# Attention heads processed in pairs in the mixer: scores, probability transposes and value products across TensorE, ScalarE and VectorE

A Trainium2 kernel in raw Bass, reviewed for correctness before it was run.

## The reference

~~~python
import jax, jax.numpy as jnp
from jax import lax
import numpy as np
D_MODEL = 1024
BATCH = 1
SEQ = 256
DEPTH = 2
CHUNK = 64
POOL_WIDTH = D_MODEL // 4
POOL_WINDOWS = (2, 4, 8, 16)
POOL_GROUPS = len(POOL_WINDOWS)
POOL_GROUP_DIM = POOL_WIDTH // POOL_GROUPS
CONV_WIDTH = D_MODEL // 4
CONV_KERNEL = 31
ATTN_HEADS = 8
HEAD_DIM = 64
ATTN_WIDTH = ATTN_HEADS * HEAD_DIM
N_BRANCH = 3
Q_BLOCK = 128
D_FF = 2816
N_EXPERTS = 8
TOP_K = 2
D_FF_EXPERT = 3584
EPS = 1e-6
N_DENSE = (DEPTH + 1) // 2
N_MOE = DEPTH // 2
OFF_POOL = 0
OFF_CONV = OFF_POOL + POOL_WIDTH
OFF_Q = OFF_CONV + 2 * CONV_WIDTH
OFF_K = OFF_Q + ATTN_WIDTH
OFF_V = OFF_K + ATTN_WIDTH
OFF_F = OFF_V + ATTN_WIDTH
OFF_G = OFF_F + ATTN_HEADS
IN_COLS = OFF_G + N_BRANCH * D_MODEL
kernel_name = "hybrid_pool_conv_fox_moe_trunk"
def rms_norm(x, g):
    xf = x.astype(jnp.float32)
    y = xf * lax.rsqrt(jnp.mean(xf * xf, axis=-1, keepdims=True) + EPS)
    return (y * g.astype(jnp.float32)).astype(x.dtype)
def layer_norm(x, g, b):
    xf = x.astype(jnp.float32)
    mu = jnp.mean(xf, axis=-1, keepdims=True)
    var = jnp.mean(jnp.square(xf - mu), axis=-1, keepdims=True)
    y = (xf - mu) * lax.rsqrt(var + EPS)
    return (y * g.astype(jnp.float32) + b.astype(jnp.float32)).astype(x.dtype)
def pool_mixer(p, w_group, scale):
    S = p.shape[1]
    pf = p.astype(jnp.float32)
    cs = jnp.cumsum(pf, axis=1)
    t = jnp.arange(1, S + 1, dtype=jnp.float32)
    outs = []
    for g, w in enumerate(POOL_WINDOWS):
        lo, hi = g * POOL_GROUP_DIM, (g + 1) * POOL_GROUP_DIM
        csg = cs[..., lo:hi]
        lagged = jnp.pad(csg, ((0, 0), (w, 0), (0, 0)))[:, :S]
        count = jnp.minimum(t, float(w))[None, :, None]
        pooled = (csg - lagged) / count - pf[..., lo:hi]
        outs.append(jnp.einsum('bsc,cd->bsd', pooled.astype(p.dtype), w_group[g]))
    return jnp.concatenate(outs, axis=-1) * scale
def conv_module(u, conv_w, conv_b, ln_g, ln_b):
    a, gate = jnp.split(u, 2, axis=-1)
    z = a * jax.nn.sigmoid(gate)
    z = lax.conv_general_dilated(
        z, conv_w[:, None, :].astype(z.dtype), window_strides=(1,),
        padding=[(CONV_KERNEL - 1, 0)], dimension_numbers=('NWC', 'WIO', 'NWC'),
        feature_group_count=CONV_WIDTH) + conv_b
    z = layer_norm(z, ln_g, ln_b)
    return jax.nn.silu(z)
def forgetting_attention(q, k, v, f_logit, q_g, k_g):
    B, S, H, Dh = q.shape
    q = rms_norm(q, q_g)
    k = rms_norm(k, k_g)
    logf = jax.nn.log_sigmoid(f_logit.astype(jnp.float32))
    c = jnp.transpose(jnp.cumsum(logf, axis=1), (0, 2, 1))
    nb = S // Q_BLOCK
    qb = q.reshape(B, nb, Q_BLOCK, H, Dh).transpose(1, 0, 3, 2, 4)
    cqb = c.reshape(B, H, nb, Q_BLOCK).transpose(2, 0, 1, 3)
    kpos = jnp.arange(S)
    scale = HEAD_DIM ** -0.5
    def block(args):
        qi, cqi, i = args
        s = jnp.einsum('bhqd,bshd->bhqs', qi, k, preferred_element_type=jnp.float32) * scale
        s = s + (cqi[..., None] - c[:, :, None, :])
        qpos = i * Q_BLOCK + jnp.arange(Q_BLOCK)
        s = jnp.where(kpos[None, :] <= qpos[:, None], s, -jnp.inf)
        prob = jax.nn.softmax(s, axis=-1).astype(v.dtype)
        return jnp.einsum('bhqs,bshd->bhqd', prob, v)
    o = lax.map(block, (qb, cqb, jnp.arange(nb)))
    return o.transpose(1, 0, 3, 2, 4).reshape(B, S, H * Dh)
def swiglu(h, w1, w3, w2):
    a = jnp.einsum('bsd,df->bsf', h, w1)
    b = jnp.einsum('bsd,df->bsf', h, w3)
    return jnp.einsum('bsf,fd->bsd', jax.nn.silu(a) * b, w2)
def moe_ffn(h, w_router, w1, w3, w2):
    logits = jnp.einsum('bsd,de->bse', h, w_router, preferred_element_type=jnp.float32)
    top_val, top_idx = lax.top_k(logits, TOP_K)
    top_w = jax.nn.softmax(top_val, axis=-1)
    gates = jnp.sum(jax.nn.one_hot(top_idx, N_EXPERTS, dtype=jnp.float32) * top_w[..., None], axis=-2)
    gates = gates.astype(h.dtype)
    out = jnp.zeros_like(h)
    for e in range(N_EXPERTS):
        out = out + gates[..., e:e + 1] * swiglu(h, w1[e], w3[e], w2[e])
    return out
def setup_inputs(seed: int = 0) -> dict:
    key = jax.random.key(seed)
    ks = jax.random.split(key, 32)
    L, D = DEPTH, D_MODEL
    nrm = lambda k, shape, fan_in: jax.random.normal(k, shape, jnp.float32) * (fan_in ** -0.5)
    gain = lambda k, shape: 1.0 + 0.05 * jax.random.normal(k, shape, jnp.float32)
    small = lambda k, shape: 0.02 * jax.random.normal(k, shape, jnp.float32)
    return {
        "x": jax.random.normal(ks[0], (BATCH, SEQ, D), jnp.float32),
        "g_mix": gain(ks[1], (L, D)),
        "w_in": nrm(ks[2], (L, D, IN_COLS), D),
        "b_gate": small(ks[3], (L, N_BRANCH * D)),
        "b_forget": jax.random.uniform(ks[4], (L, ATTN_HEADS), jnp.float32, 1.0, 6.0),
        "pool_w": nrm(ks[5], (L, POOL_GROUPS, POOL_GROUP_DIM, POOL_GROUP_DIM), POOL_GROUP_DIM),
        "pool_scale": gain(ks[6], (L, POOL_WIDTH)),
        "conv_w": nrm(ks[7], (L, CONV_KERNEL, CONV_WIDTH), CONV_KERNEL),
        "conv_b": small(ks[8], (L, CONV_WIDTH)),
        "conv_ln_g": gain(ks[9], (L, CONV_WIDTH)),
        "conv_ln_b": small(ks[10], (L, CONV_WIDTH)),
        "q_norm_g": gain(ks[11], (L, HEAD_DIM)),
        "k_norm_g": gain(ks[12], (L, HEAD_DIM)),
        "w_br_pool": nrm(ks[13], (L, POOL_WIDTH, D), POOL_WIDTH),
        "w_br_conv": nrm(ks[14], (L, CONV_WIDTH, D), CONV_WIDTH),
        "w_br_attn": nrm(ks[15], (L, ATTN_WIDTH, D), ATTN_WIDTH),
        "w_out": nrm(ks[16], (L, D, D), D),
        "g_ffn": gain(ks[17], (L, D)),
        "ffn_w1": nrm(ks[18], (N_DENSE, D, D_FF), D),
        "ffn_w3": nrm(ks[19], (N_DENSE, D, D_FF), D),
        "ffn_w2": nrm(ks[20], (N_DENSE, D_FF, D), D_FF),
        "router_w": nrm(ks[21], (N_MOE, D, N_EXPERTS), D),
        "exp_w1": nrm(ks[22], (N_MOE, N_EXPERTS, D, D_FF_EXPERT), D),
        "exp_w3": nrm(ks[23], (N_MOE, N_EXPERTS, D, D_FF_EXPERT), D),
        "exp_w2": nrm(ks[24], (N_MOE, N_EXPERTS, D_FF_EXPERT, D), D_FF_EXPERT),
    }
def reference(x, g_mix, w_in, b_gate, b_forget, pool_w, pool_scale, conv_w, conv_b,
              conv_ln_g, conv_ln_b, q_norm_g, k_norm_g, w_br_pool, w_br_conv, w_br_attn,
              w_out, g_ffn, ffn_w1, ffn_w3, ffn_w2, router_w, exp_w1, exp_w3, exp_w2):
    B, S, D = x.shape
    for l in range(DEPTH):
        h = rms_norm(x, g_mix[l])
        u = jnp.einsum('bsd,dc->bsc', h, w_in[l])
        y_pool = pool_mixer(u[..., OFF_POOL:OFF_CONV], pool_w[l], pool_scale[l])
        y_conv = conv_module(u[..., OFF_CONV:OFF_Q], conv_w[l], conv_b[l], conv_ln_g[l], conv_ln_b[l])
        q = u[..., OFF_Q:OFF_K].reshape(B, S, ATTN_HEADS, HEAD_DIM)
        k = u[..., OFF_K:OFF_V].reshape(B, S, ATTN_HEADS, HEAD_DIM)
        v = u[..., OFF_V:OFF_F].reshape(B, S, ATTN_HEADS, HEAD_DIM)
        f_logit = u[..., OFF_F:OFF_G] + b_forget[l]
        y_attn = forgetting_attention(q, k, v, f_logit, q_norm_g[l], k_norm_g[l])
        gates = jax.nn.sigmoid(u[..., OFF_G:] + b_gate[l]).reshape(B, S, N_BRANCH, D)
        merged = (gates[:, :, 0] * jnp.einsum('bsc,cd->bsd', y_pool, w_br_pool[l])
                  + gates[:, :, 1] * jnp.einsum('bsc,cd->bsd', y_conv, w_br_conv[l])
                  + gates[:, :, 2] * jnp.einsum('bsc,cd->bsd', y_attn, w_br_attn[l]))
        x = x + jnp.einsum('bsd,de->bse', merged, w_out[l])
        h = rms_norm(x, g_ffn[l])
        if l % 2 == 0:
            i = l // 2
            x = x + swiglu(h, ffn_w1[i], ffn_w3[i], ffn_w2[i])
        else:
            i = l // 2
            x = x + moe_ffn(h, router_w[i], exp_w1[i], exp_w3[i], exp_w2[i])
    return x
_drawn_inputs = setup_inputs
def setup_inputs(seed=0):
    import zlib
    import numpy as np
    out = dict(_drawn_inputs(seed))
    spreads = {}
    factors = {'b_gate': 2.678, 'conv_ln_b': 2.748, 'k_norm_g': 3.007}
    for name, (base, spread) in spreads.items():
        noise = np.random.default_rng([zlib.crc32(name.encode()), seed]).standard_normal(out[name].shape)
        drawn = base * np.exp(spread * noise) if base else spread * noise
        out[name] = __import__('jax').numpy.asarray(drawn.astype(out[name].dtype))
    for name, factor in factors.items():
        out[name] = (out[name] * factor).astype(out[name].dtype)
    return out
~~~

## The kernel before

This version passed the check below.

Parts that the change does not touch are left out, as marked.

~~~python
from contextlib import ExitStack
import numpy as np
import concourse.bass as bass
from concourse import mybir
F32 = mybir.dt.float32
F32R = mybir.dt.float32r
I32 = mybir.dt.int32
U32 = mybir.dt.uint32
ALU = mybir.AluOpType
ACT = mybir.ActivationFunctionType
AX_X = mybir.AxisListType.X
P = 128
D = 1024
KC = D // P
S = 256
TT = S // P
DEPTH = 2
HEADS = 8
HD = 64
WINDOWS = (2, 4, 8, 16)
TAPS = 31
PAD = TAPS - 1
CONVC = 2
OFF_POOL, OFF_CONV, OFF_Q, OFF_K, OFF_V, OFF_F, OFF_G = 0, 256, 768, 1280, 1792, 2304, 2312
D_FF = 2816
D_EXP = 3584
EXPERTS = 8
EXTRA_JOBS = 3
EPS = 1e-6
NEG = -1e30
RING = 6
PIECE = 2048
C_IDENT, C_HALVES, C_UPTO, C_ONES, C_AFTER, C_BEFORE, C_MASK, C_IOTA, C_POOL = range(9)
N_CONST = C_POOL + 3 * len(WINDOWS)
A_GMIX, A_GFFN, A_BGATE, A_PSCALE, A_CONVW, A_CONVB, A_LNG, A_LNB, A_QG, A_KG, A_BF = (
    0, 8, 16, 40, 42, 104, 106, 108, 110, 111, 112)
A_EPS, A_EPS64, A_POOLW, A_WF, A_ROUTER = 120, 121, 122, 378, 442
N_PARAM = A_ROUTER + 56 + P
SMALL = 2 * KC * 8 - 8 + P
P_V, P_CONV, P_Q, P_K, P_POOL, P_GATE, P_BRPOOL, P_BRCONV, P_BRATTN, P_OUT = 0, 2, 4, 6, 8, 9, 21, 22, 23, 25
MIX_PIECES = 29
DENSE_BLOCKS = D_FF // S
DENSE_PIECES = 3 * DENSE_BLOCKS
EXP_BLOCKS = D_EXP // 512
JOB_PIECES = 6 * EXP_BLOCKS
WIDE = 3
BASE = [0, MIX_PIECES + DENSE_PIECES]
DENSE0 = MIX_PIECES
MOE0 = BASE[1] + MIX_PIECES
UNITS = 37
ACT_UNITS = [0, 1, 3, 8] + list(range(9, 21))
DVE_UNITS = [2, 4, 5, 6, 7] + list(range(21, 37))
UNIT_PIECE = list(range(21)) + [21] * 4 + [22] * 4 + [23] * 2 + [24] * 2 + list(range(25, 29))
UNIT_BANK = [0, 1, 2, 4, 5, 0, 1, 2, 4] + [u % 3 for u in range(9, UNITS - 1)] + [1]
UNIT_BEFORE = [max((v for v in range(u) if UNIT_BANK[v] == UNIT_BANK[u]), default=None) for u in range(UNITS)]
UNIT_LAST = [u + 1 == UNITS or UNIT_PIECE[u + 1] != UNIT_PIECE[u] for u in range(UNITS)]
PARTS = UNIT_LAST.count(False)
PAIRS = EXPERTS // 2
PAIRS_MAX = (EXPERTS + EXTRA_JOBS + 1) // 2
GATHER_PARTS = ((0, 0), (0, 1), (1, 0), (1, 1), (0, 2), (0, 3), (1, 2), (1, 3))
GATHER_BANKS = (0, 5, 6, 1)
GATHER_FIRST = (0, 5, 6, 7)
COMBINE_BANKS = (5, 4, 6, 7)
XG_BANKS, X_BANKS = (4, 0, 1, 2), (3, 6, 4, 3)
GROUPS = ((0, 0), (1, 0), (0, 1), (1, 1))
TURN_BANKS = (4, 7)
TAPS_AT = {6: 6, 7: 6, 8: 1, 9: 1, 10: 2, 11: 2, 12: 6, 13: 5, 14: 5, 15: 4, 16: 5, 17: 4}
TAPS_AHEAD = {12: 2, 13: 3, 14: 2, 15: 3, 16: 3, 17: 2}
HIGH_ORDER = {0: 1, 4: 2, 5: 3, 6: 4, 2: 5, 7: 6}
LOW_ORDER = {0: 1, 4: 2, 5: 3, 6: 4, 2: 5, 7: 6}
# ... lines 71 to 82 left out
def trunk(nc, xt, consts, params, w_in, w_br_pool, w_br_conv, w_br_attn, w_out,
          ffn_w1, ffn_w3, ffn_w2, exp_w1, exp_w3, exp_w2, out):
    with ExitStack() as ctx:
        def sb(name, shape, dt=F32):
            return ctx.enter_context(nc.sbuf_tensor(name, shape, dt))
        def sem(name):
            return ctx.enter_context(nc.semaphore(name))
        bank = [ctx.enter_context(nc.psum_tensor(f"bank{i}", [P, 512], F32)) for i in range(8)]
        with ExitStack() as loaded:
            raw = [loaded.enter_context(nc.sbuf_tensor(f"raw{i}", [P, PIECE], F32)) for i in range(RING)]
# ... lines 93 to 96 left out
        with ExitStack() as normed:
            def nb(name, shape, dt=F32R):
                return normed.enter_context(nc.sbuf_tensor(name, shape, dt))
# ... lines 100 to 115 left out
        with ExitStack() as mix:
            def mb(name, shape, dt=F32):
                return mix.enter_context(nc.sbuf_tensor(name, shape, dt))
# ... lines 119 to 129 left out
            vt = mb("vt", [P, TT, 512])
            crow = mb("bias_rows", [P, 3 * P], F32R)
            maskr = mb("mask_r", [P, P], F32R)
            identr = mb("ident_r", [P, P], F32R)
            nlf = mb("neg_log_forget", [P, TT, 64])
            sel8 = mb("head_rows", [P, 8], F32R)
            prob = mb("prob", [P, 2, 384])
            probT = mb("probT", [P, 384])
        yf = cs
        attn = rt[:, S:2 * S], rinv[:, S:2 * S]
        qk = hf
        xgf = gate[:, 0:8, :]
        qsq = gate[:, 20:24, :].rearrange("p a b -> p (a b)").rearrange("p (u n) -> p u n", u=2)
        pt_ = gate[:, 18:20, :]
        pooled = gate[:, 16:18, :]
        with ExitStack() as dense_:
            def db(name, shape, dt=F32):
                return dense_.enter_context(nc.sbuf_tensor(name, shape, dt))
            db("fill_first", [P, 4240])
            gH = db("g_high", [P, 512], F32R)
            gL = db("g_low", [P, 512], F32R)
            gH2 = db("g_high_last", [P, 512], F32R)[:]
            gL2 = db("g_low_last", [P, 512], F32R)[:]
            zero = db("zero", [P, 512], F32R)
            sl = db("sl", [P, 512])
            gu = db("gu", [P, 512])
        slE = hf[:, 0:4, :].rearrange("p a b -> p (a b)")
        guE = hf[:, 4:8, :].rearrange("p a b -> p (a b)")
        sb("fill_ht", [P, 16])
        htH = sb("ht_high", [P, TT, D], F32R)
        htL = sb("ht_low", [P, TT, D], F32R)
# ... lines 161 to 206 left out
        def unit_ready(eng, l, u):
            if UNIT_LAST[u]:
                eng.wait_ge(s["used"], BASE[l] + UNIT_PIECE[u] + 1)
            else:
                eng.wait_ge(s["unit_part"], PARTS * l + UNIT_LAST[:u + 1].count(False))
        def x_ready(eng, nn, m):
            if nn == 0:
# ... lines 214 to 216 left out
            else:
                eng.wait_ge(s["unit_used_dve"], len(DVE_UNITS) * (nn // 2) + DVE_UNITS.index(33 + m) + 1)
        def load_piece(sp, c, r, src, k):
            if not (isinstance(r, int) and c < RING):
                sp.wait_ge(s["used"], num(c - RING + 1, r))
            sp.dma_start(fold(raw[c % RING][:], k), src).then_inc(raw_in[c % RING], 16)
        def split_high(act, c, r=0):
            act.wait_ge(raw_in[c % RING], r * 16 + 16 * (c // RING + 1))
            nc.scalar.activation(wh[c % RING][:], raw[c % RING][:], ACT.Copy).then_inc(s["high_done"], 1)
        def split_low(dve, c, r=0):
            dve.wait_ge(s["high_done"], num(c + 1, r))
            nc.vector.tensor_tensor(wl[c % RING][:], raw[c % RING][:], wh[c % RING][:].bitcast(F32),
                                    ALU.subtract).then_inc(s["split_done"], 1)
        def take_piece(pe, c, r=0, k=KC):
            pe.wait_ge(s["split_done"], num(c + 1, r))
            return fold(wh[c % RING][:], k), fold(wl[c % RING][:], k)
        def products(pe, dst, terms, start=True, stop=True):
            for i, (lh, ll, rh, rl) in enumerate(terms):
                pe.matmul(dst, lh, rh, start=start and i == 0, stop=False)
# ... lines 236 to 311 left out
        def _(pool):
            for l in range(DEPTH):
                pool.wait_ge(s["f_soft"], 2 * l + 2)
                nc.gpsimd.memset(nlf[:], 0.0).then_inc(s["nlf_zero"], 1)
                pool.wait_ge(s["nlf_zero"], l + 1)
                nc.gpsimd.memset(crow[64:P, :].bitcast(F32), 0.0).then_inc(s["rows_zero"], 1)
                for m in range(4):
                    pool.wait_ge(s["unit_used_dve"], len(DVE_UNITS) * l + DVE_UNITS.index(25 + m) + 1)
                    dst = hf[:, 2 * m:2 * m + 2, :]
                    nc.gpsimd.tensor_tensor(dst, dst, gate[:, 8 + 2 * m:8 + 2 * m + 2, :],
                                            ALU.add).then_inc(s["two_merged"], 1)
            pool.wait_ge(s["unit_used_dve"], len(DVE_UNITS) + DVE_UNITS.index(33) + 1)
            nc.gpsimd.memset(permT[:].bitcast(F32), 0.0).then_inc(s["m_ptout"], 2)
            pool.wait_ge(s["m_ptout"], 2)
# ... lines 326 to 329 left out
        def _(act):
# ... lines 331 to 350 left out
            def small_params(l):
                act.wait_ge(s["par_in"], 32)
                nc.scalar.activation(half[:], A(l, A_BGATE, 24), ACT.Copy, scale=0.5).then_inc(s["wf_high"], 1)
                nc.scalar.activation(wfH[:], A(l, A_WF, SMALL), ACT.Copy).then_inc(s["wf_high"], 1)
            def norm(nn, ahead=()):
                act.wait_ge(s["norm_stats"], nn + 1)
# ... lines 357 to 360 left out
                for g in range(4):
                    act.wait_ge(s["norm_h"], 8 * nn + 2 * g + 2)
                    nc.scalar.activation(hH[:, 2 * g:2 * g + 2, :], hf[:, 2 * g:2 * g + 2, :],
                                         ACT.Copy).then_inc(s["h_high_done"], 1)
            def mixer(l):
                b = BASE[l]
# ... lines 367 to 374 left out
                                                   bias=half[:, g:g + 1], scale=0.5)
                    ins.then_inc(s["unit_used_act"], 1)
                def attn_out(c):
                    act.wait_ge(s["pv"], 8 * l + 2 * c + 2)
                    if c >= 2:
                        act.wait_ge(s["y_low_done"], 6 * l + LOW_ORDER[4 + c - 2])
                    nc.scalar.activation(attn[c % 2], bank[7][:, 0:S], ACT.Copy).then_inc(s["values_copied"], 1)
                def attn_high(c):
                    act.wait_ge(s["values_copied"], 4 * l + c + 1)
                    nc.scalar.activation(yH[:, 4 + c, :], attn[c % 2], ACT.Copy).then_inc(s["y_high_done"], 1)
                def merged_high(m):
                    act.wait_ge(s["merged"], 4 * l + m + 1)
                    nc.scalar.activation(hH[:, 2 * m:2 * m + 2, :], hf[:, 2 * m:2 * m + 2, :], ACT.Copy,
                                         scale=0.5).then_inc(s["merged_high"], 1)
                for n in range(3, MIX_PIECES):
                    if 16 <= n <= 23:
                        h = n - 16
                        act.wait_ge(s["prob_t"], 8 * l + h + 1)
                        if h:
                            act.wait_ge(s["pv"], 8 * l + h)
                        nc.scalar.activation(probT[:], bank[6][:, 0:384], ACT.Copy).then_inc(s["prob_t_out"], 1)
                    if 14 <= n <= 21:
                        h = n - 14
                        act.wait_ge(s["max_done"], 2 * (8 * l + h) + 2)
                        for t, (a, z) in enumerate(((0, 128), (128, 384))):
                            nc.scalar.activation(prob[:, h % 2, a:z], bank[4 + h % 2][:, a:z], ACT.Exp,
                                                 bias=negmax[:, h % 2, t:t + 1],
                                                 accum_out=psum_[:, h % 2, t:t + 1]).then_inc(s["exp_done"], 1)
                    if n == 6:
                        act.wait_ge(s["f_soft"], 2 * l + 1)
                        nc.scalar.activation(fg[:, 2, :], fg[:, 1, :], ACT.Exp, scale=-1.0).then_inc(s["act_step"], 1)
                        act.wait_ge(s["act_step"], 2 * l + 1)
                        nc.scalar.activation(fg[:, 3, :], fg[:, 2, :], ACT.Ln, bias=C(C_ONES)[:, 0:1]).then_inc(s["act_step"], 1)
                    if n == 5:
                        nc.scalar.activation(identr[:], ident, ACT.Copy).then_inc(s["consts_r"], 1)
                        nc.scalar.activation(maskr[:], C(C_MASK), ACT.Copy).then_inc(s["consts_r"], 1)
                    if n == 13:
                        act.wait_ge(s["pooled_ready"], l + 1)
                        nc.scalar.activation(pooled, fold(bank[3][:], 2), ACT.Copy).then_inc(s["pool_in_ready"], 1)
                    if n == 15:
                        act.wait_ge(s["y_full"], 2 * l + 1)
                        nc.scalar.activation(yH[:, 0:2, :], yf[:], ACT.Copy).then_inc(s["y_high_done"], 1)
                    if n in (18, 20, 22):
                        attn_high((n - 18) // 2)
# ... lines 419 to 425 left out
                    if n == 23:
                        act.wait_ge(s["ln_v"], 2 * l + 2)
                        nc.scalar.activation(cs[:], cv[:], ACT.Tanh, scale=0.5).then_inc(s["ln_th"], 1)
                        act.wait_ge(s["y_full"], 2 * l + 2)
                        nc.scalar.activation(yH[:, 2:4, :], yf[:], ACT.Copy).then_inc(s["y_high_done"], 1)
                        attn_out(3)
                        attn_high(3)
# ... lines 433 to 452 left out
                    if 8 <= n <= 11:
                        u = n - 4
                        act.wait_ge(s["qk_stats"], 4 * l + u - P_Q + 1)
                        if u > P_Q:
                            act.wait_ge(s["unit_used_dve"], len(DVE_UNITS) * l + DVE_UNITS.index(u - 1) + 1)
                        q = u < P_K
                        nc.scalar.activation(rt[:], bank[6 + u % 2][:], ACT.Sqrt,
                                             bias=A(0, A_EPS64 if q else A_EPS),
                                             scale=1.0 if q else 1.0 / HD).then_inc(s["qk_root"], 1)
                    if n == 11:
                        unit_ready(act, l, P_POOL)
                        nc.scalar.activation(pt_, fold(bank[UNIT_BANK[P_POOL]][:], 2), ACT.Copy).then_inc(s["unit_used_act"], 1)
                    if n == 12:
                        act.wait_ge(s["bias_sum"], l + 1)
                        nc.scalar.activation(crow[0:64, :], bank[6][0:64, 0:384], ACT.Copy).then_inc(s["bias_high"], 1)
                    if 12 <= n <= 22:
                        gate_out(n - 3)
# ... lines 470 to 488 left out
            def dense():
                norm(1)
                def block_steps(par_, before, last=False, first=False):
                    if first:
                        act.wait_ge(s["d_scaled"], 2)
# ... lines 494 to 497 left out
                    act.wait_ge(s["d_mult"], before + 1)
                    nc.scalar.activation(gH2 if last else gH[:], gu[:], ACT.Copy).then_inc(s["d_high"], 1)
                def pair(i, first=False):
                    for u in range(2):
                        c = DENSE0 + 2 + 3 * u
# ... lines 503 to 519 left out
            def experts():
# ... lines 521 to 530 left out
                def x_out(f):
                    t, half_ = GROUPS[f]
                    act.wait_ge(s["x_turned"], f + 1)
                    nc.scalar.activation(xacc[:, t, 512 * half_:512 * half_ + 512], bank[X_BANKS[f]][:],
                                         ACT.Copy).then_inc(s["x_copied"], 1)
                x_out(0)
                x_out(1)
                def gathers_out(ns, p, first=GATHER_BANKS):
                    for n in ns:
# ... lines 540 to 542 left out
                        b = first[n] if n < 4 else GATHER_BANKS[n - 4]
                        nc.scalar.activation(dst, fold(bank[b][:], 2), ACT.Copy).then_inc(s["m_gout"], 1)
                def y_out(j):
                    act.wait_ge(s["used"], j * JOB_PIECES + MOE0)
# ... lines 547 to 550 left out
                def t_high(count, a):
                    act.wait_ge(s["m_t"], count)
                    nc.scalar.activation(geH[:, 512 * a:512 * a + 512], bank[TURN_BANKS[a]][:], ACT.Copy).then_inc(s["m_high"], 1)
                def silu(up_done, a):
                    act.wait_ge(s["used"], up_done)
# ... lines 556 to 561 left out
                def job(j, p, b):
# ... lines 563 to 571 left out
                    for i in range(WIDE):
                        for k in range(2):
                            split_high(act, c + k, r0)
                        if i == WIDE - 1:
                            act.wait_ge(s["m_permt"], j + 1)
                            nc.scalar.activation(permT[:], bank[4][:, 0:S], ACT.Copy).then_inc(s["m_ptout"], 1)
                            nc.scalar.activation(gslot[:], bank[4][:, S:S + 1], ACT.Copy).then_inc(s["m_ptout"], 1)
                        for k in range(2, 7):
                            split_high(act, c + k, r0)
# ... lines 581 to 584 left out
                        if first and i == 0:
                            act.wait_ge(s["r_lg"], 1)
                            nc.scalar.activation(wt[:, 1, :], wt[:, 0, :], ACT.Exp).then_inc(s["r_exp"], 1)
                            nc.scalar.activation(root2[:, 0:1], warm, ACT.Silu)
                        for k in range(7, 12 if i else 10):
# ... lines 590 to 615 left out
            act.wait_ge(s["first_in"], 16)
            nc.scalar.activation(wh[0][:, 0:PIECE // 2], raw[0][:, 0:PIECE // 2], ACT.Copy).then_inc(s["first_high"], 1)
            for m in range(2, 4):
                x_scaled(0, m)
            act.wait_ge(raw_in[0], 16)
            nc.scalar.activation(wh[0][:, PIECE // 2:], raw[0][:, PIECE // 2:], ACT.Copy).then_inc(s["high_done"], 1)
            for m in range(2, 4):
                squares(0, m)
# ... lines 624 to 631 left out
        def _(dve):
# ... lines 633 to 666 left out
            def mixer(l):
# ... lines 668 to 676 left out
                def run_taps(n):
                    for c, k in taps[tapped[0]:tapped[0] + n]:
# ... lines 679 to 688 left out
                        else:
                            ins.then_inc(s["ln_taps"], 1)
                def head_max(h):
                    dve.wait_ge(s["scores"], 8 * l + h + 1)
                    for t, (a, z) in enumerate(((0, 128), (128, 384))):
                        nc.vector.tensor_reduce(negmax[:, h % 2, t:t + 1], bank[4 + h % 2][:, a:z], AX_X, ALU.max,
                                                negate=True).then_inc(s["max_done"], 1)
                def head_norm(h):
                    dve.wait_ge(s["exp_done"], 2 * (8 * l + h) + 2)
                    step(nc.vector.reciprocal(pinv[:, h % 2, :], psum_[:, h % 2, :]))
                    stepped()
                    for t, (a, z) in enumerate(((0, 128), (128, 384))):
                        nc.vector.tensor_scalar(prob[:, h % 2, a:z], prob[:, h % 2, a:z], pinv[:, h % 2, t:t + 1],
                                                None, ALU.mult).then_inc(s["prob_done"], 1)
                def branch(u):
                    br, m = divmod(u - 21, 4)
# ... lines 705 to 708 left out
                    ins = nc.vector.scalar_tensor_tensor(out=to, in0=g, scalar=1.0, in1=fold(bank[UNIT_BANK[u]][:], 2),
                                                         op0=ALU.add, op1=ALU.mult)
                    ins.then_inc(s["unit_used_dve"], 1)
                    if br == 2:
                        dve.wait_ge(s["unit_used_dve"], len(DVE_UNITS) * l + DVE_UNITS.index(u) + 1)
                        dve.wait_ge(s["two_merged"], 4 * l + m + 1)
                        nc.vector.tensor_tensor(dst, dst, g, ALU.add).then_inc(s["merged"], 1)
                def residual(u):
                    m = u - 33
                    unit_ready(dve, l, u)
                    if m == 0:
                        step(nc.vector.tensor_tensor(xT[:, 1, :], xT[:, 1, :], bank[4][:, S:2 * S], ALU.add))
                        stepped()
                        nc.vector.tensor_tensor(xT[:, 0, :], xT[:, 0, :], bank[UNIT_BANK[u]][:, 0:S],
                                                ALU.add).then_inc(s["unit_used_dve"], 1)
                        return
                    nc.vector.tensor_tensor(xT[:, 2 * m:2 * m + 2, :], xT[:, 2 * m:2 * m + 2, :],
                                            fold(bank[UNIT_BANK[u]][:], 2), ALU.add).then_inc(s["unit_used_dve"], 1)
                def merged_low(m):
                    dve.wait_ge(s["merged_high"], 4 * l + m + 1)
                    nc.vector.scalar_tensor_tensor(
                        out=hL[:, 2 * m:2 * m + 2, :], in0=hf[:, 2 * m:2 * m + 2, :], scalar=0.5,
                        in1=hH[:, 2 * m:2 * m + 2, :].bitcast(F32), op0=ALU.mult,
                        op1=ALU.subtract).then_inc(s["merged_low"], 1)
                def y_low_attn(c):
                    dve.wait_ge(s["y_high_done"], 6 * l + HIGH_ORDER[4 + c])
                    nc.vector.tensor_tensor(yL[:, 4 + c, :], attn[c % 2], yH[:, 4 + c, :].bitcast(F32),
                                            ALU.subtract).then_inc(s["y_low_done"], 1)
                for n in range(3, MIX_PIECES):
                    if 14 <= n <= 21:
                        head_max(n - 14)
                    run_taps(TAPS_AHEAD.get(n, 0))
                    if n == 14:
                        dve.wait_ge(s["pool_lin"], l + 1)
                        for c in range(2):
                            ins = nc.vector.tensor_scalar(yf[:, c, :], bank[3][:, c * S:c * S + S], A(l, A_PSCALE + c),
                                                          None, ALU.mult)
                        ins.then_inc(s["y_full"], 1)
                    if 14 <= n <= 21:
                        head_norm(n - 14)
                    if n == 16:
                        dve.wait_ge(s["y_high_done"], 6 * l + 1)
                        nc.vector.tensor_tensor(yL[:, 0:2, :], yf[:], yH[:, 0:2, :].bitcast(F32),
                                                ALU.subtract).then_inc(s["y_low_done"], 1)
                    if n in (19, 21):
                        y_low_attn((n - 19) // 2)
                    if n == 20:
                        dve.wait_ge(s["ln_mean"], l + 1)
                        for c in range(CONVC):
                            nc.vector.scalar_tensor_tensor(out=cv[:, c, :], in0=bank[3][:, 0:S], scalar=-1.0 / 256,
                                                           in1=cv[:, c, :], op0=ALU.mult, op1=ALU.add).then_inc(s["ln_zc"], 1)
                    if n == 22:
                        dve.wait_ge(s["ln_root"], l + 1)
                        step(nc.vector.reciprocal(rinv[:, 0:S], rt[:, 0:S]))
                        stepped()
                        for c in range(CONVC):
# ... lines 765 to 808 left out
                    if n == 6:
                        dve.wait_ge(s["unit_used_act"], len(ACT_UNITS) * l + ACT_UNITS.index(3) + 1)
                        step(nc.vector.tensor_scalar(cs[:], cs[:], 0.5, 0.5, ALU.mult, ALU.add))
                        stepped()
                        nc.vector.tensor_tensor(zp[:, :, PAD:], cs[:], fold(bank[UNIT_BANK[2]][:], 2),
                                                ALU.mult).then_inc(s["unit_used_dve"], 1)
                        dve.wait_ge(s["unit_used_dve"], len(DVE_UNITS) * l + 1)
                    if 8 <= n <= 11:
                        u = n - 4
# ... lines 818 to 820 left out
                        nc.vector.scalar_tensor_tensor(
                            out=qk[:, 2 * (u - P_Q):2 * (u - P_Q) + 2, :], in0=fold(bank[UNIT_BANK[u]][:], 2),
                            scalar=A(l, A_QG if u < P_K else A_KG), in1=fold(rinv[:], 2),
                            op0=ALU.mult, op1=ALU.mult).then_inc(s["unit_used_dve"], 1)
                    if n == 9:
                        dve.wait_ge(s["act_step"], 2 * l + 2)
# ... lines 827 to 838 left out
                for m in range(4):
# ... lines 840 to 845 left out
                    if m == 3:
                        split_low(dve, (MOE0 if l else DENSE0) + 2)
                dve.wait_ge(s["unit_used_dve"], len(DVE_UNITS) * (l + 1))
            def dense():
                norm(1)
                def block_steps(par_, before, last=False, first=False):
                    if last:
                        dve.wait_ge(s["d_low"], before)
# ... lines 854 to 870 left out
                    nc.vector.tensor_tensor(gL2 if last else gL[:], gu[:], (gH2 if last else gH[:]).bitcast(F32),
                                            ALU.subtract).then_inc(s["d_low"], 1)
                def pair(i, first=False):
                    for u in range(2):
                        c = DENSE0 + 2 + 3 * u
# ... lines 876 to 966 left out
            def job_counts():
# ... lines 968 to 992 left out
                nc.vector.tensor_copy(jobi[:], jobf[:]).then_inc(s["jobs_ready"], 1)
            def make_perm(dst, j, name):
                for t in range(TT):
                    nc.vector.tensor_scalar(dst[:, t, :], C(C_IOTA), jobs[:, 1, t, bass.ds(j, 1)], jobs[:, 0, t, bass.ds(j, 1)],
                                            ALU.is_equal, ALU.mult).then_inc(s[name], 1)
            def add_rows(count, q):
                dve.wait_ge(s["m_comb"], count + q + 1)
                dst = xacc[:, q // 2, 512 * (q % 2):512 * (q % 2) + 512]
                nc.vector.tensor_tensor(dst, dst, bank[COMBINE_BANKS[q]][:], ALU.add).then_inc(s["m_add"], 1)
            def experts():
                route()
# ... lines 1004 to 1102 left out
        def _(pe):
# ... lines 1104 to 1106 left out
            def norm_stats(nn, m):
# ... lines 1108 to 1110 left out
                if m == 3:
                    ins.then_inc(s["norm_stats"], 1)
            def small_h(dst, at, nn):
                terms = []
                for k in range(KC):
# ... lines 1116 to 1125 left out
            def bank_free(l, u):
                v = UNIT_BEFORE[u]
                if v is not None:
                    who, name = (ACT_UNITS, "unit_used_act") if v in ACT_UNITS else (DVE_UNITS, "unit_used_dve")
                    pe.wait_ge(s[name], len(who) * l + who.index(v) + 1)
            def channel_unit(l, u, H, L, act_h, act_l, columns, between=None):
                bank_free(l, u)
                K = H.shape[1]
# ... lines 1134 to 1168 left out
            def mixer(l):
                b = BASE[l]
                def values_first():
                    H, L = fold(wh[b % RING][:], KC), fold(wl[b % RING][:], KC)
# ... lines 1173 to 1197 left out
                def q_k_stats(u):
                    if l == 0 and u == P_Q:
                        pe.wait_ge(s["const_in"], 16)
                    pe.wait_ge(s["qk_sq"], 4 * l + u - P_Q + 1)
                    pe.matmul(bank[6 + u % 2][:], C(C_HALVES), qsq[:, u % 2, :], start=True, stop=True).then_inc(s["qk_stats"], 1)
                def pool_means():
                    pe.wait_ge(s["unit_used_act"], len(ACT_UNITS) * l + 4)
                    pe.wait_ge(s["f_soft"], 2 * l + 2)
                    for c in range(2):
# ... lines 1207 to 1215 left out
                    pe.wait_ge(s["pool_in_ready"], l + 1)
                    for c in range(2):
                        ins = pe.matmul(bank[3][:, c * S:c * S + S], A(l, A_POOLW + P * c, P), pooled[:, c, :], start=True, stop=True)
                    ins.then_inc(s["pool_lin"], 1)
                def ln_sum(src, at, name):
                    for c in range(CONVC):
                        ins = pe.matmul(bank[3][:, at:at + S], C(C_ONES), src[:, c, :], start=c == 0, stop=c == 1)
                    ins.then_inc(s[name], 1)
                def bias_sums():
                    pe.wait_ge(s["nlf_in"], 2 * l + 2)
                    pe.wait_ge(s["qk_root"], 4 * l + 3)
                    pe.matmul(bank[6][0:64, 0:128], nlf[:, 0, :], C(C_UPTO), start=True, stop=True)
                    pe.matmul(bank[6][0:64, 128:384], nlf[:, 0, :], C(C_UPTO, 2), start=True, stop=False)
                    pe.matmul(bank[6][0:64, 256:384], nlf[:, 1, :], C(C_UPTO), start=False,
                              stop=True).then_inc(s["bias_sum"], 1)
                def head_scores(h):
                    if h % 4 == 0:
                        pe.wait_ge(s["unit_used_dve"], len(DVE_UNITS) * l + DVE_UNITS.index(P_K + h // 4) + 1)
                    if h == 0:
                        pe.wait_ge(s["bias_low"], l + 1)
                        pe.wait_ge(s["consts_r"], 2 * l + 2)
                        pe.wait_ge(s["head_rows"], l + 1)
                        pe.wait_ge(s["rows_zero"], l + 1)
                    if h >= 2:
                        pe.wait_ge(s["exp_done"], 2 * (8 * l + h - 2) + 2)
                    B = bank[4 + h % 2]
                    rows = slice(64 * (h % 2), 64 * (h % 2) + 64)
                    q, k = qk[rows, h // 2, :], qk[rows, 4 + h // 2, :]
                    pe.matmul(B[:, 0:384], sel8[:, h:h + 1].to_broadcast([P, P]), crow[:], start=True, stop=False)
                    pe.matmul(B[:, 0:128], identr[:], maskr[:], start=False, stop=False)
                    pe.matmul(B[:, 256:384], identr[:], maskr[:], start=False, stop=False)
                    pe.matmul(B[:, 0:128], q[:, 0:P], k[:, 0:P], start=False, stop=False)
                    pe.matmul(B[:, 128:384], q[:, P:S], k, start=False, stop=True).then_inc(s["scores"], 1)
                def head_turn(h):
                    pe.wait_ge(s["prob_done"], 2 * (8 * l + h) + 2)
                    if h >= 1:
                        pe.wait_ge(s["prob_t_out"], 8 * l + h)
                    for t in range(3):
                        ins = pe.transpose(bank[6][:, t * P:t * P + P], prob[:, h % 2, t * P:t * P + P], ident)
                    ins.then_inc(s["prob_t"], 1)
                def head_values(h):
                    pe.wait_ge(s["prob_t_out"], 8 * l + h + 1)
                    if h >= 2 and h % 2 == 0:
                        pe.wait_ge(s["values_copied"], 4 * l + h // 2)
                    rows = slice(64 * (h % 2), 64 * (h % 2) + 64)
                    v = slice(HD * h, HD * h + HD)
                    pe.matmul(bank[7][rows, 0:S], vt[:, 0, v], probT[:, 0:S], start=True, stop=False)
                    pe.matmul(bank[7][rows, P:S], vt[:, 1, v], probT[:, S:S + P], start=False,
                              stop=True).then_inc(s["pv"], 1)
                for n in range(P_BRPOOL):
                    if n == P_V:
                        values_first()
                        continue
                    H, L = take_piece(pe, b + n)
                    if n in (P_V + 1, P_POOL):
                        bank_free(l, n)
                        a_h, a_l = (hH, hL) if n == P_POOL else (yH, yL)
                        for t in range(TT):
                            if t and n == P_POOL:
                                q_k_stats(n - 1)
                            elif t:
                                norm_column()
                            ins = products(pe, bank[UNIT_BANK[n]][:, t * 256:t * 256 + 256], [
                                (a_h[:, k, t * P:t * P + P], a_l[:, k, t * P:t * P + P], H[:, k, :], L[:, k, :])
                                for k in range(KC)])
                        ins.then_inc(s["used"], 1)
                    else:
                        if n == P_Q:
                            pe.wait_ge(s["unit_used_act"], len(ACT_UNITS) * l + 1)
                        channel_unit(l, n, H, L, hH, hL, 0, (lambda: q_k_stats(n - 1)) if 5 <= n <= 7 else None)
                    if n == P_V + 1:
                        pe.wait_ge(s["wf_low"], l + 1)
                        small_h(bank[3][:, S:2 * S], 0, 2 * l)
                    if n == 2:
                        small_turn(3, S, l + 1, "f_logits")
                    if n == 9:
                        bias_sums()
                    if n == 9:
                        pool_means()
                    if n == 10:
                        pool_map()
                    if n == 16:
                        pe.wait_ge(s["y_full"], 2 * l + 1)
                        pe.wait_ge(s["ln_taps"], 2 * l + 2)
                        ln_sum(cv, 0, "ln_mean")
                    if n == 19:
                        pe.wait_ge(s["ln_sq"], l + 1)
                        ln_sum(cs, S, "ln_var")
                    if 10 <= n <= 17:
                        head_scores(n - 10)
                    if 12 <= n <= 19:
                        head_turn(n - 12)
                    if 13 <= n <= 20:
                        head_values(n - 13)
                u = 21
                for n in range(P_BRPOOL, P_OUT):
                    first, K, units = {P_BRPOOL: (0, 2, 4), P_BRCONV: (2, 2, 4), P_BRATTN: (4, 4, 2), P_BRATTN + 1: (4, 4, 2)}[n]
                    need = {P_BRPOOL: LOW_ORDER[0], P_BRCONV: LOW_ORDER[2], P_BRATTN: 6, P_BRATTN + 1: 6}[n]
                    pe.wait_ge(s["y_low_done"], 6 * l + need)
                    H, L = take_piece(pe, b + n, 0, K)
                    for m in range(units):
                        channel_unit(l, u, H, L, yH[:, first:first + K, :], yL[:, first:first + K, :], 256 * m)
                        u += 1
                for n in range(P_OUT, MIX_PIECES):
                    def part_ready(k):
                        if k % 2 == 0:
                            pe.wait_ge(s["merged_low"], 4 * l + k // 2 + 1)
                    H, L = take_piece(pe, b + n)
                    if n == P_OUT:
# ... lines 1325 to 1341 left out
            def dense():
                def up(c, r, b, H_in=hH, L_in=hL, ahead=False):
                    H, L = take_piece(pe, c, r)
# ... lines 1345 to 1362 left out
                def down(c, r, count, stop=False):
                    gh, gl = (gH2, gL2) if stop else (gH, gL)
                    H, L = take_piece(pe, c, r, 2)
# ... lines 1366 to 1386 left out
            def experts():
# ... lines 1388 to 1406 left out
                pe.matmul(bank[7][:, 64:72], C(C_ONES), sel[0], start=True, stop=False)
                pe.matmul(bank[7][:, 64:72], C(C_ONES), sel[1], start=False, stop=True).then_inc(s["r_rank"], 1)
                pe.wait_ge(s["norm_root"], 4)
                for f in range(2):
# ... lines 1411 to 1422 left out
                def up(c, r, banks, kn, side, gathered=None):
                    for k0 in range(0, KC, kn):
                        if gathered is not None and k0:
                            pe.wait_ge(s["m_gout"], gathered)
                        H, L = take_piece(pe, c, r, kn)
# ... lines 1428 to 1442 left out
                def down(c, r, count, us, start=False, stop=False):
                    for u in us:
                        pe.wait_ge(s["m_low"], count + u // 2)
                        H, L = take_piece(pe, c, r, 2)
# ... lines 1447 to 1576 left out
def kernel(**inputs):
# ... lines 1578 to 1589 left out
    aps = [nc.dram_tensor(n, a.shape, mybir.dt.from_np(a.dtype), kind="ExternalInput").ap() for n, a in arrays.items()]
    out = nc.dram_tensor("out", (1, S, D), F32, kind="ExternalOutput").ap()
# ... lines 1592 to 1594 left out
~~~

## The change

The mixer's attention now handles two heads per step instead of one, so that the two 64-row score products and the two 64-column value products sit next to each other on TensorE and can use different parts of the array at once. All six probability transposes of a pair are issued together. The odd head's transposes go to the free last quarter of bank 6 and the free upper half of bank 7, and ScalarE copies them into `probT_odd`, a slice of the gate buffer that is idle at that point. The semaphore counts for `prob_t`, `prob_t_out` and `pv` are rewritten for four pairs per layer.

~~~diff
--- before.py
+++ after.py
@@ -141,8 +141,9 @@
         xgf = gate[:, 0:8, :]
         qsq = gate[:, 20:24, :].rearrange("p a b -> p (a b)").rearrange("p (u n) -> p u n", u=2)
         pt_ = gate[:, 18:20, :]
         pooled = gate[:, 16:18, :]
+        probT_odd = gate[:, 22:24, :].rearrange("p a b -> p (a b)")
         with ExitStack() as dense_:
             def db(name, shape, dt=F32):
                 return dense_.enter_context(nc.sbuf_tensor(name, shape, dt))
             db("fill_first", [P, 4240])
@@ -386,21 +387,23 @@
                     act.wait_ge(s["merged"], 4 * l + m + 1)
                     nc.scalar.activation(hH[:, 2 * m:2 * m + 2, :], hf[:, 2 * m:2 * m + 2, :], ACT.Copy,
                                          scale=0.5).then_inc(s["merged_high"], 1)
                 for n in range(3, MIX_PIECES):
-                    if 16 <= n <= 23:
-                        h = n - 16
-                        act.wait_ge(s["prob_t"], 8 * l + h + 1)
-                        if h:
-                            act.wait_ge(s["pv"], 8 * l + h)
+                    if n in (16, 18, 20, 22):
+                        j = (n - 16) // 2
+                        act.wait_ge(s["prob_t"], 4 * l + j + 1)
+                        if j:
+                            act.wait_ge(s["pv"], 8 * l + 2 * j)
                         nc.scalar.activation(probT[:], bank[6][:, 0:384], ACT.Copy).then_inc(s["prob_t_out"], 1)
-                    if 14 <= n <= 21:
-                        h = n - 14
-                        act.wait_ge(s["max_done"], 2 * (8 * l + h) + 2)
-                        for t, (a, z) in enumerate(((0, 128), (128, 384))):
-                            nc.scalar.activation(prob[:, h % 2, a:z], bank[4 + h % 2][:, a:z], ACT.Exp,
-                                                 bias=negmax[:, h % 2, t:t + 1],
-                                                 accum_out=psum_[:, h % 2, t:t + 1]).then_inc(s["exp_done"], 1)
+                        nc.scalar.activation(probT_odd[:, 0:128], bank[6][:, 384:512], ACT.Copy).then_inc(s["prob_t_out"], 1)
+                        nc.scalar.activation(probT_odd[:, 128:384], bank[7][:, S:2 * S], ACT.Copy).then_inc(s["prob_t_out"], 1)
+                    if n in (14, 16, 18, 20):
+                        for h in (n - 14, n - 13):
+                            act.wait_ge(s["max_done"], 2 * (8 * l + h) + 2)
+                            for t, (a, z) in enumerate(((0, 128), (128, 384))):
+                                nc.scalar.activation(prob[:, h % 2, a:z], bank[4 + h % 2][:, a:z], ACT.Exp,
+                                                     bias=negmax[:, h % 2, t:t + 1],
+                                                     accum_out=psum_[:, h % 2, t:t + 1]).then_inc(s["exp_done"], 1)
                     if n == 6:
                         act.wait_ge(s["f_soft"], 2 * l + 1)
                         nc.scalar.activation(fg[:, 2, :], fg[:, 1, :], ACT.Exp, scale=-1.0).then_inc(s["act_step"], 1)
                         act.wait_ge(s["act_step"], 2 * l + 1)
@@ -734,19 +737,21 @@
                     dve.wait_ge(s["y_high_done"], 6 * l + HIGH_ORDER[4 + c])
                     nc.vector.tensor_tensor(yL[:, 4 + c, :], attn[c % 2], yH[:, 4 + c, :].bitcast(F32),
                                             ALU.subtract).then_inc(s["y_low_done"], 1)
                 for n in range(3, MIX_PIECES):
-                    if 14 <= n <= 21:
+                    if n in (14, 16, 18, 20):
                         head_max(n - 14)
+                        head_max(n - 13)
                     run_taps(TAPS_AHEAD.get(n, 0))
                     if n == 14:
                         dve.wait_ge(s["pool_lin"], l + 1)
                         for c in range(2):
                             ins = nc.vector.tensor_scalar(yf[:, c, :], bank[3][:, c * S:c * S + S], A(l, A_PSCALE + c),
                                                           None, ALU.mult)
                         ins.then_inc(s["y_full"], 1)
-                    if 14 <= n <= 21:
+                    if n in (14, 16, 18, 20):
                         head_norm(n - 14)
+                        head_norm(n - 13)
                     if n == 16:
                         dve.wait_ge(s["y_high_done"], 6 * l + 1)
                         nc.vector.tensor_tensor(yL[:, 0:2, :], yf[:], yH[:, 0:2, :].bitcast(F32),
                                                 ALU.subtract).then_inc(s["y_low_done"], 1)
@@ -1227,42 +1232,51 @@
                     pe.matmul(bank[6][0:64, 0:128], nlf[:, 0, :], C(C_UPTO), start=True, stop=True)
                     pe.matmul(bank[6][0:64, 128:384], nlf[:, 0, :], C(C_UPTO, 2), start=True, stop=False)
                     pe.matmul(bank[6][0:64, 256:384], nlf[:, 1, :], C(C_UPTO), start=False,
                               stop=True).then_inc(s["bias_sum"], 1)
-                def head_scores(h):
-                    if h % 4 == 0:
-                        pe.wait_ge(s["unit_used_dve"], len(DVE_UNITS) * l + DVE_UNITS.index(P_K + h // 4) + 1)
-                    if h == 0:
+                def pair_scores(j):
+                    pe.wait_ge(s["unit_used_dve"], len(DVE_UNITS) * l + DVE_UNITS.index(P_K + j // 2) + 1)
+                    if j == 0:
                         pe.wait_ge(s["bias_low"], l + 1)
                         pe.wait_ge(s["consts_r"], 2 * l + 2)
                         pe.wait_ge(s["head_rows"], l + 1)
                         pe.wait_ge(s["rows_zero"], l + 1)
-                    if h >= 2:
-                        pe.wait_ge(s["exp_done"], 2 * (8 * l + h - 2) + 2)
-                    B = bank[4 + h % 2]
-                    rows = slice(64 * (h % 2), 64 * (h % 2) + 64)
-                    q, k = qk[rows, h // 2, :], qk[rows, 4 + h // 2, :]
-                    pe.matmul(B[:, 0:384], sel8[:, h:h + 1].to_broadcast([P, P]), crow[:], start=True, stop=False)
-                    pe.matmul(B[:, 0:128], identr[:], maskr[:], start=False, stop=False)
-                    pe.matmul(B[:, 256:384], identr[:], maskr[:], start=False, stop=False)
-                    pe.matmul(B[:, 0:128], q[:, 0:P], k[:, 0:P], start=False, stop=False)
-                    pe.matmul(B[:, 128:384], q[:, P:S], k, start=False, stop=True).then_inc(s["scores"], 1)
-                def head_turn(h):
-                    pe.wait_ge(s["prob_done"], 2 * (8 * l + h) + 2)
-                    if h >= 1:
-                        pe.wait_ge(s["prob_t_out"], 8 * l + h)
-                    for t in range(3):
-                        ins = pe.transpose(bank[6][:, t * P:t * P + P], prob[:, h % 2, t * P:t * P + P], ident)
+                    else:
+                        pe.wait_ge(s["exp_done"], 2 * (8 * l + 2 * j))
+                    for a in range(2):
+                        B = bank[4 + a]
+                        pe.matmul(B[:, 0:384], sel8[:, 2 * j + a:2 * j + a + 1].to_broadcast([P, P]), crow[:], start=True, stop=False)
+                        pe.matmul(B[:, 0:128], identr[:], maskr[:], start=False, stop=False)
+                        pe.matmul(B[:, 256:384], identr[:], maskr[:], start=False, stop=False)
+                    for a in range(2):
+                        rows = slice(64 * a, 64 * a + 64)
+                        pe.matmul(bank[4 + a][:, 0:128], qk[rows, j, 0:P], qk[rows, 4 + j, 0:P], start=False, stop=False)
+                    for a in range(2):
+                        rows = slice(64 * a, 64 * a + 64)
+                        pe.matmul(bank[4 + a][:, 128:384], qk[rows, j, P:S], qk[rows, 4 + j, :], start=False,
+                                  stop=True).then_inc(s["scores"], 1)
+                def pair_turn(j):
+                    even = [bank[6][:, t * P:t * P + P] for t in range(3)]
+                    odd = [bank[6][:, 384:512], bank[7][:, S:S + P], bank[7][:, S + P:2 * S]]
+                    if j >= 1:
+                        pe.wait_ge(s["prob_t_out"], 12 * l + 3 * j)
+                    for a, dst in enumerate((even, odd)):
+                        pe.wait_ge(s["prob_done"], 2 * (8 * l + 2 * j + a) + 2)
+                        for t in range(3):
+                            ins = pe.transpose(dst[t], prob[:, a, t * P:t * P + P], ident)
                     ins.then_inc(s["prob_t"], 1)
-                def head_values(h):
-                    pe.wait_ge(s["prob_t_out"], 8 * l + h + 1)
-                    if h >= 2 and h % 2 == 0:
-                        pe.wait_ge(s["values_copied"], 4 * l + h // 2)
-                    rows = slice(64 * (h % 2), 64 * (h % 2) + 64)
-                    v = slice(HD * h, HD * h + HD)
-                    pe.matmul(bank[7][rows, 0:S], vt[:, 0, v], probT[:, 0:S], start=True, stop=False)
-                    pe.matmul(bank[7][rows, P:S], vt[:, 1, v], probT[:, S:S + P], start=False,
-                              stop=True).then_inc(s["pv"], 1)
+                def pair_values(j):
+                    pe.wait_ge(s["prob_t_out"], 12 * l + 3 * j + 3)
+                    if j >= 1:
+                        pe.wait_ge(s["values_copied"], 4 * l + j)
+                    turned = probT, probT_odd
+                    for a in range(2):
+                        v = slice(HD * (2 * j + a), HD * (2 * j + a) + HD)
+                        pe.matmul(bank[7][64 * a:64 * a + 64, 0:S], vt[:, 0, v], turned[a][:, 0:S], start=True, stop=False)
+                    for a in range(2):
+                        v = slice(HD * (2 * j + a), HD * (2 * j + a) + HD)
+                        pe.matmul(bank[7][64 * a:64 * a + 64, P:S], vt[:, 1, v], turned[a][:, S:S + P], start=False,
+                                  stop=True).then_inc(s["pv"], 1)
                 for n in range(P_BRPOOL):
                     if n == P_V:
                         values_first()
                         continue
@@ -1300,14 +1314,14 @@
                         ln_sum(cv, 0, "ln_mean")
                     if n == 19:
                         pe.wait_ge(s["ln_sq"], l + 1)
                         ln_sum(cs, S, "ln_var")
-                    if 10 <= n <= 17:
-                        head_scores(n - 10)
-                    if 12 <= n <= 19:
-                        head_turn(n - 12)
-                    if 13 <= n <= 20:
-                        head_values(n - 13)
+                    if n in (10, 12, 14, 16):
+                        pair_scores((n - 10) // 2)
+                    if n in (12, 14, 16, 18):
+                        pair_turn((n - 12) // 2)
+                    if n in (13, 15, 17, 19):
+                        pair_values((n - 13) // 2)
                 u = 21
                 for n in range(P_BRPOOL, P_OUT):
                     first, K, units = {P_BRPOOL: (0, 2, 4), P_BRCONV: (2, 2, 4), P_BRATTN: (4, 4, 2), P_BRATTN + 1: (4, 4, 2)}[n]
                     need = {P_BRPOOL: LOW_ORDER[0], P_BRCONV: LOW_ORDER[2], P_BRATTN: 6, P_BRATTN + 1: 6}[n]
~~~

## The check

The check is the build for the chip, then a run in the instruction-level simulator with its race detector on. The run must end, and the outputs must be finite and agree with the reference within bounds. The ways it can end:

A. it passes
B. a data race: two accesses to the same memory (SBUF, PSUM or DRAM) that nothing orders, a PSUM bank conflict among them
C. a semaphore race: a wait that different increments can meet, or an increment or clear that is not ordered with a wait and can change what the wait sees
D. deadlock or hang: instructions wait on each other for ever, whether the build finds the cycle, the simulator stops, or the run times out
E. NaN or inf turns up in an output or on the way
F. wrong values: finite, but they differ from the reference by more than the check allows
G. a read of memory that was never written or still holds another tile's data, or an access out of bounds
H. the build refuses the kernel: no space, an operand or instruction that the hardware rules do not allow, or a check of the builder such as low-precision accumulation
I. the chip stops the program with an error

## The review, before the run

**Counts.**
- `prob_t` rises once per pair (4 per layer) and is awaited at `4 * l + j + 1`.
- `prob_t_out` rises three times per pair (12 per layer). It is awaited at `12 * l + 3 * j` before the next turn and at `12 * l + 3 * j + 3` before the values.
- `scores`, `pv`, `max_done`, `exp_done` and `prob_done` keep their per-layer totals. `pv` rises by two per pair, so `8 * l + 2 * j` means pair j-1 is finished.

All of these agree.

**Deadlock.** With n as the piece index of each engine's loop:
- PE 10+2j produces the scores.
- DVE and ACT 14+2j produce max, exp and norm.
- PE 12+2j turns the pair, and ACT 16+2j copies it out.
- PE 13+2j forms the values.

`pair_scores(1)` at PE 12 needs the exps of ACT 14. Those need only PE 10 and DVE 14. Gate units, ring loads and the split stages keep their earlier distances. No cycle found.

**`prob`, `negmax`, `psum_`.** ACT 16 waits `prob_t` before it overwrites `prob` with heads 2 and 3. Scores of pair j wait for `exp_done` of pair j-1, which also protects `negmax`. Safe.

**`probT_odd` = gate 22:24.**
- Its earlier user, the odd half of `qsq`, is last read by PE at n=8, long before the first `prob_t`.
- Its later user is gate unit 20. The code that writes it is not shown, but it must wait for PE's piece 20, which follows `pair_values(3)` on PE.
- The dtype should match, because `gate` is read without a bitcast elsewhere.

**Layout.** Odd blocks t=0, 1, 2 land in columns 0:128, 128:256 and 256:384 of `probT_odd`. That is the order `turned[a][:, 0:S]` and `[:, S:S + P]` expect.

**Accumulation bits.** `pair_values` opens the groups on partitions 0:64 and 64:128 before closing either. Each start clears only its own quadrants of the bank, as the Trainium skill's PSUM page measures, so the interleaving is sound. The scores use banks 4 and 5 separately. The transposes never accumulate.

**Bank 6.** The next turn waits for all three copies of the previous pair. For j=0, `bias_low` and the exp chain order the earlier users. Safe.

**Bank 7: the least trusted place.** It now has two roles. Columns 0:S hold the values that `attn_out` reads on ScalarE. Columns S:2S receive two odd-head transposes from TensorE.

`attn_out(c)` reads `bank[7][:, 0:S]` after `pv` reaches 2c+2. It must sit at ACT n=17+2c. The old `pv` of 2 needed the head-1 copy at ACT 17, and `attn_high(0)` at ACT 18 needs `values_copied`.

`pair_turn(j)` writes `bank[7][:, S:S + P]` and `bank[7][:, S + P:2 * S]`. For j=1 its waits are:
- `prob_t_out` >= 12l+3, raised by the copies at ACT 16.
- `prob_done` for heads 2 and 3, raised by DVE 16 from the exps at ACT 16.

Both are met by ACT work that precedes `attn_out(0)` in program order. The only wait on `values_copied` is in `pair_values(1)`, at PE 15, after the turn at PE 14. `pair_scores(2)` waits only for `exp_done` and for VectorE's earlier use of unit 7, and unit 14's bank wait reaches only gate unit 11.

So ScalarE's read of bank 7 and TensorE's write to the same bank, on all 128 partitions, have no ordering edge. The same holds for turn 2 against `attn_out(1)` and turn 3 against `attn_out(2)`, in both layers.

The columns are disjoint, so no bytes clash. The PSUM page says a collision goes by bank and quadrant, not by address. The earlier code kept such pairs apart. `head_values` waited for `values_copied` before it touched bank 7 again, and exp waits for both maxima before it reads the bank.

In likely timing, unit 14's products (48 matmuls) separate the two accesses. A detector that goes by bytes or by actual overlap would therefore stay quiet. One that goes by ordering per bank would report it. A wait for `values_copied >= 4 * l + j` at the head of `pair_turn` would close the hole.

**Numerics.** Same operations and same accumulation order per head.

Chances: A 36, B 55, C 2, D 2, E 1, F 2, G 1, H 1, I 0.

Forecast: B.

## The result

The version failed with a data race.

~~~text
PsumBankConflict: PSUM bank conflict (core 0): Activation READ(bank7) and the earlier PE WRITE(bank7) both use PSUM bank 7, partitions 0-31, and nothing orders them: the earlier instruction is PE instruction #846 and engine Activation is only synchronized with PE instructions through #831. Two engines may not access one 2048-byte PSUM bank within the same 32-partition quadrant at the same time, reads included and whether or not their bytes overlap (here partitions 0-127 on PE and 0-127 on Activation): the bank is one single-ported RAM per partition and the hardware does not arbitrate. On trn2 the NEFF runs to completion and NRT reports TRAINIUM_NC_ERROR_TYPE_PSUM_COLLISION (NRT_EXEC_COMPLETED_WITH_ERR, code 1004), a colliding read can return corrupted data and a colliding Activation or DVE write is mostly dropped; measured for every pairing of a PE write, an Activation read or write and a DVE read or write in one block, clean across quadrants and across banks. Order the two with a semaphore wait, or put them on different banks. (neuron-cc's scheduler fences such pairs, in a pass concourse does not run; Tile serializes the accesses to each PSUM bank.)
Prior Instruction I-5336 :  PE Matmult out=[dt.float32@bank7_set+256:[[512, 128], [1, 128]]] in=[dt.float32@cst_set:[[2560, 128], [1, 128]], dt.float32@prob_set+512:[[768, 128], [1, 128]]] start_tensor_calc=True stop_tensor_calc=True is_transpose=True tile_size=(128, 128) tile_position=(0, 0) 
Current Instruction I-1217 : ACT Activation wait:S[pv]>=2 out=[dt.float32@rt_set+256:[[512, 128], [1, 256]]] in=[dt.float32@bank7_set:[[512, 128], [1, 256]], 0, 1, 0] func=ActivationFunctionType.Copy  update:S[values_copied]++1
~~~

## The repair

A later version passed the same check. Against the failing version:

~~~diff
--- before.py
+++ after.py
@@ -1255,18 +1255,20 @@
                         pe.matmul(bank[4 + a][:, 128:384], qk[rows, j, P:S], qk[rows, 4 + j, :], start=False,
                                   stop=True).then_inc(s["scores"], 1)
                 def pair_turn(j):
                     even = [bank[6][:, t * P:t * P + P] for t in range(3)]
                     odd = [bank[6][:, 384:512], bank[7][:, S:S + P], bank[7][:, S + P:2 * S]]
                     if j >= 1:
                         pe.wait_ge(s["prob_t_out"], 12 * l + 3 * j)
                     for a, dst in enumerate((even, odd)):
                         pe.wait_ge(s["prob_done"], 2 * (8 * l + 2 * j + a) + 2)
+                        if a and j:
+                            pe.wait_ge(s["values_copied"], 4 * l + j)
                         for t in range(3):
                             ins = pe.transpose(dst[t], prob[:, a, t * P:t * P + P], ident)
                     ins.then_inc(s["prob_t"], 1)
                 def pair_values(j):
                     pe.wait_ge(s["prob_t_out"], 12 * l + 3 * j + 3)
                     if j >= 1:
                         pe.wait_ge(s["values_copied"], 4 * l + j)
                     turned = probT, probT_odd
                     for a in range(2):
~~~

## Why

**The fault.** The change gives TensorE a second use of bank 7 within the attention and leaves the old guard where it was. `odd = [bank[6][:, 384:512], bank[7][:, S:S + P], bank[7][:, S + P:2 * S]]` sends two transposes per pair into the upper half of the bank. The lower half holds the values that ScalarE reads in `nc.scalar.activation(attn[c % 2], bank[7][:, 0:S], ACT.Copy)`.

Before the change, the head transposes went only to bank 6. The attention values were written to bank 7 only by `head_values`, which waited for `values_copied` before each pair after a layer's first.

**The two instructions.**
- The Activation waits `S[pv]>=2`. By `act.wait_ge(s["pv"], 8 * l + 2 * c + 2)` this is `attn_out(0)` of layer 0. Its output at `rt_set+256` is `attn[0]`.
- The PE instruction reads `prob_set+512` with 768 elements per row. That is 384 + 128, so a = 1 and t = 1: the odd head's second block. It writes `bank7_set+256`, and is the first block of a turn to reach bank 7.

**Which turn.**
- Pair 0's turn precedes `pair_values(0)` on PE, whose two `pv` increments the Activation waited for. It is therefore ordered.
- Turns 2 and 3 follow `pair_values(1)`, which waits `values_copied >= 4 * l + 1`, raised by this very Activation.
- Only `pair_turn(1)`, on PE at n = 14, is left.

**Why nothing orders them.** `pair_turn(1)` waits `prob_t_out >= 3` and `prob_done` for heads 2 and 3. The first comes from the ScalarE copies at n = 16, the second from VectorE after the exps at n = 16. `attn_out(0)` must come later on ScalarE, because its `pv` needs the n = 16 copies, and before the n = 18 copies: had it followed those, their wait `prob_t >= 2` would have ordered it after the turn. So the turn can run before, during or after that read. On PE the one printed wait on `values_copied` is in `pair_values`, which for pair 1 stands at n = 15.

**The numbers in the message.** If only matmuls and transposes are numbered, #846 is 15 after #831. `pair_scores(2)` issues 6 + 2 + 2 = 10, and the turn's fifth transpose is the one named. That makes #831 the last product of unit 14. It fits ScalarE having waited for unit 14 in `gate_out(n - 3)` at n = 17 before the read. The exact place of the `attn_out(0)` call is in a part left out, so this last step is an inference.

The columns are disjoint (0:256 against 256:384). The checker orders accesses by bank and quadrant, as its text says.

**The repair.** Its whole content is

`if a and j:` / `pe.wait_ge(s["values_copied"], 4 * l + j)`

before the odd transposes. For j = 1, 2, 3 it waits for `attn_out(0)`, `attn_out(1)` and `attn_out(2)`, each of which raises `values_copied` by one. The read of the previous pair is then complete before TensorE writes bank 7.

Testing `a` leaves the even head's transposes, all in bank 6, unheld. Testing `j` skips the first pair, which has no earlier pair in its layer.

No cycle arises. `attn_out(j-1)` needs `pv` from `pair_values(j-1)`, which precedes `pair_turn(j)` on PE, and the later version passed. This is a real ordering edge, so it cures the fault. The old wait in `pair_values` remains and is now implied by PE's order.

**Not settled.** The run stopped at the first conflict. That pairs 2 and 3, and layer 1, lacked the same edge was not seen in the run; it follows from the printed code if the later `attn_out` calls are placed like the first. Whether the rest of the failing version gave right values was not reached.

## On a chip

Yes, if the two overlap in time: the Trainium skill's PSUM page measures a TensorE write against a ScalarE read in one bank and quadrant, disjoint columns included, as a collision that ends with status 1004 and mostly returns wrong data to the reader. Here the read carries a pair's attention values into `attn`. This kernel was not run on a chip, so whether the timing there would collide is not shown.

## The review in hindsight

The review was right in letter, place and remedy. The deciding step was to ask of `pair_turn(j)` which of its waits reaches `attn_out(j-1)`. It found that `prob_t_out` and `prob_done` are met by ScalarE work that precedes that read (for `prob_done`, through VectorE), and that `values_copied` is awaited one piece later, in `pair_values`. It then applied the rule by bank and quadrant rather than by bytes. The wait it proposed has the count that the repair uses.

One step was weak: "In likely timing, unit 14's products (48 matmuls) separate the two accesses." It assumed that ScalarE would read as soon as `pv` was met. ScalarE runs its own queue, and at n = 17 the printed `gate_out(n - 3)` is `gate_out(14)`, which is for that very unit. The message has ScalarE synchronised through #831. The count of 15 puts that after unit 14, so those products probably separate nothing. The order of `gate_out(14)` and `attn_out(0)` within the trip is in lines left out, so the review could not have settled it, but it should not have leaned on the gap. That estimate supported the 36 it kept for a pass.

## What to carry to other kernels

When a change puts a new writer into the unused half of a PSUM bank, treat the whole bank in each touched 32-partition quadrant as one resource, and list every other engine's access to any part of it. For each new write, find a wait that reaches the last earlier access, read or write, by each other engine, and check that each other engine's next access waits for the write. A guard that stands before an older writer does not cover a new writer placed earlier in the queue. Disjoint columns and a comfortable gap in expected timing are not an ordering.
